# A change to a kernel

A Trainium2 kernel in raw Bass. Each change is traced through the code before it is run; then its result is given, and at the end why.

## The inputs

From the reference program:

~~~python
D_MODEL = 1024
BATCH = 1
SEQ = 256
DEPTH = 2
N_A_LAYERS = DEPTH // 2
N_B_LAYERS = DEPTH - N_A_LAYERS
N_DENSE = (DEPTH + 1) // 2
N_MOE = DEPTH // 2
D_RNN = D_MODEL
N_LRU_BLOCKS = 8
LRU_BW = D_RNN // N_LRU_BLOCKS
CONV_W = 4
LRU_C = 8.0
N_HEADS = 16
HEAD_DIM = 64
D_ATTN = N_HEADS * HEAD_DIM
Q_BLOCK = 128
D_FF = 2816
N_EXPERTS = 8
TOP_K = 2
D_EXP = 3584
EPS = 1e-6
kernel_name = "yoco_rglru_fox_moe_hybrid"
_drawn_inputs = setup_inputs
def setup_inputs(seed: int = 0) -> dict:
    key = jax.random.key(seed)
    ks = jax.random.split(key, 24)
    f32 = jnp.float32
    def nrm(k, shape, fan_in):
        return jax.random.normal(k, shape, f32) * (fan_in ** -0.5)
    x = jax.random.normal(ks[0], (BATCH, SEQ, D_MODEL), f32)
    norm_g = 1.0 + 0.02 * jax.random.normal(ks[1], (DEPTH, 2, D_MODEL), f32)
    lru_w_in = nrm(ks[2], (N_A_LAYERS, D_MODEL, 2 * D_RNN), D_MODEL)
    lru_conv_w = nrm(ks[3], (N_A_LAYERS, CONV_W, D_RNN), CONV_W)
    lru_conv_b = 0.02 * jax.random.normal(ks[4], (N_A_LAYERS, D_RNN), f32)
    lru_gate_w = nrm(ks[5], (N_A_LAYERS, 2, N_LRU_BLOCKS, LRU_BW, LRU_BW), LRU_BW)
    lru_gate_b = 0.1 * jax.random.normal(ks[6], (N_A_LAYERS, 2, D_RNN), f32)
    u = jax.random.uniform(ks[7], (N_A_LAYERS, D_RNN), f32, minval=0.9, maxval=0.999)
    s = u ** (1.0 / LRU_C)
    lru_lambda = jnp.log(s) - jnp.log1p(-s)
    lru_w_out = nrm(ks[8], (N_A_LAYERS, D_RNN, D_MODEL), D_RNN)
    kv_norm_g = 1.0 + 0.02 * jax.random.normal(ks[9], (D_MODEL,), f32)
    w_kvf = nrm(ks[10], (D_MODEL, 2 * D_ATTN + N_HEADS), D_MODEL)
    b_f = 3.0 + 0.5 * jax.random.normal(ks[11], (N_HEADS,), f32)
    fox_w_qg = nrm(ks[12], (N_B_LAYERS, D_MODEL, 2 * D_ATTN), D_MODEL)
    fox_w_o = nrm(ks[13], (N_B_LAYERS, D_ATTN, D_MODEL), D_ATTN)
    mlp_w_gu = nrm(ks[14], (N_DENSE, D_MODEL, 2 * D_FF), D_MODEL)
    mlp_w_down = nrm(ks[15], (N_DENSE, D_FF, D_MODEL), D_FF)
    moe_router = nrm(ks[16], (N_MOE, D_MODEL, N_EXPERTS), D_MODEL)
    moe_w_gu = nrm(ks[17], (N_MOE, N_EXPERTS, D_MODEL, 2 * D_EXP), D_MODEL)
    moe_w_down = nrm(ks[18], (N_MOE, N_EXPERTS, D_EXP, D_MODEL), D_EXP)
    final_norm_g = 1.0 + 0.02 * jax.random.normal(ks[19], (D_MODEL,), f32)
    return {"x": x, "norm_g": norm_g, "lru_w_in": lru_w_in, "lru_conv_w": lru_conv_w,
            "lru_conv_b": lru_conv_b, "lru_gate_w": lru_gate_w, "lru_gate_b": lru_gate_b,
            "lru_lambda": lru_lambda, "lru_w_out": lru_w_out, "kv_norm_g": kv_norm_g,
            "w_kvf": w_kvf, "b_f": b_f, "fox_w_qg": fox_w_qg, "fox_w_o": fox_w_o,
            "mlp_w_gu": mlp_w_gu, "mlp_w_down": mlp_w_down, "moe_router": moe_router,
            "moe_w_gu": moe_w_gu, "moe_w_down": moe_w_down, "final_norm_g": final_norm_g}
def setup_inputs(seed=0):
    import zlib
    import numpy as np
    out = dict(_drawn_inputs(seed))
    spreads = {}
    factors = {'kv_norm_g': 3.728, 'final_norm_g': 2.83}
    for name, (base, spread) in spreads.items():
        noise = np.random.default_rng([zlib.crc32(name.encode()), seed]).standard_normal(out[name].shape)
        drawn = base * np.exp(spread * noise) if base else spread * noise
        out[name] = __import__('jax').numpy.asarray(drawn.astype(out[name].dtype))
    for name, factor in factors.items():
        out[name] = (out[name] * factor).astype(out[name].dtype)
    return out
~~~

## The kernel

This version passes the check below. Parts that the changes do not touch are left out, as marked.

~~~python
from contextlib import ExitStack
import concourse.bass as bass
from concourse import mybir
P = 128
D = 1024
T = 256
NT = T // P
KD = D // P
NHEADS = 16
HD = D // NHEADS
D_FF = 2816
D_EXP = 3584
NE = 8
# ... lines 14 to 17 left out
UW = 2048
RAW = 6
SPL = 3
LEAD = SPL - 1
HALF = D // 2
PS = 3
U_XB, U_GB, U_OUT = 0, 4, 8
PAIRS = D_FF // (2 * P)
U_FF = 12
# ... lines 27 to 37 stand in the diff
    f32, f32r, bf16, i32 = mybir.dt.float32, mybir.dt.float32r, mybir.dt.bfloat16, mybir.dt.int32
    ALU, ACT, AX = mybir.AluOpType, mybir.ActivationFunctionType, mybir.AxisListType
    ctx = ExitStack()
    with ctx:
        def sb(name, shape, dt=f32, into=ctx):
            return into.enter_context(nc.sbuf_tensor(name, shape, dt))
        def sem(name):
            return ctx.enter_context(nc.semaphore(name))
        raw = sb("raw", [P, RAW, UW])
        w_hi = sb("w_hi", [P, SPL, UW], f32r)
        w_lo = sb("w_lo", [P, SPL, UW], f32r)
        act_hi = sb("act_hi", [P, KD, T], f32r)
        act_lo = sb("act_lo", [P, KD, T], f32r)
# ... lines 51 to 53 left out
        xs = sb("xs", [P, NT, D])
        ident = sb("ident", [P, P])
        ident_bf = sb("ident_bf", [P, P], bf16)
        ones = sb("ones", [P, T])
        upto = sb("upto", [P, P])
        before = sb("before", [P, P])
        maskf = sb("maskf", [P, P])
        mask_bf = sb("mask_bf", [P, P], bf16)
        iota = sb("iota", [P, P])
# ... lines 63 to 75 left out
        neghalf = sb("neghalf", [P, NT])
        lam_s = sb("lam_s", [P, 8, KD])
        m4ls = sb("m4ls", [P, KD])
        negmax = sb("negmax", [P, PS, NT])
        psums = sb("psums", [P, PS, NT])
        pinv = sb("pinv", [P, PS, NT])
        route = sb("route", [P, 12, NT, NE])
# ... lines 83 to 93 stand in the diff
            rc = sb("rc", [P, KD, T], f32, lru)
            gelu = sb("gelu", [P, KD, T], f32, lru)
            gate_w = sb("gate_w", [P, 2 * KD, P], f32, lru)
            i_sb = sb("i_sb", [P, 2, 2, T], f32, lru)
        th = xs[:, :, :].rearrange("p t d -> p (t d)").rearrange("p (c n) -> p c n", c=KD)
# ... lines 99 to 106 left out
            prob = sb("prob", [P, PS, 3 * P], f32, att)
            prob_T = sb("prob_T", [P, 2, 3 * P], f32, att)
        tg = th
# ... lines 110 to 124 stand in the diff
        smallw_loaded, gfin_loaded, stored = (sem(n) for n in ("smallw_loaded", "gfin_loaded", "stored"))
        blank, consts, consts_v = sem("blank"), sem("consts"), sem("consts_v")
        rows_T, cols_ready = sem("rows_T"), sem("cols_ready")
        small_hi, small_lo = sem("small_hi"), sem("small_lo")
        lam_abs, lam_exp = sem("lam_abs"), sem("lam_exp")
        sq_act, sq_dve, msq_ready, rstd_ready, xs_ready = (sem(n) for n in ("sq_act", "sq_dve", "msq_ready", "rstd_ready", "xs_ready"))
        norm_T, act_hi_done, act_lo_done = sem("norm_T"), sem("act_hi_done"), sem("act_lo_done")
        link_v = sem("link_v")
        pad_ready, xb_ready, tap0_ready, xc_ready, gates_done = (sem(n) for n in ("pad_ready", "xb_ready", "tap0_ready", "xc_ready", "gates_done"))
        sig_done, loga_ready, decay_done, bx_done, sqrt_done, gelu_done = (sem(n) for n in ("sig_done", "loga_ready", "decay_done", "bx_done", "sqrt_done", "gelu_done"))
        yl_ready, alt_hi_done, alt_lo_done, x_added = (sem(n) for n in ("yl_ready", "alt_hi_done", "alt_lo_done", "x_added"))
        silu_done, h_done, hid_hi_done, hid_lo_done = (sem(n) for n in ("silu_done", "h_done", "hid_hi_done", "hid_lo_done"))
        f_done, f_abs, f_exp, c_blank, c_ready, c_hi_done, c_lo_done, c_sel_ready = (sem(n) for n in ("f_done", "f_abs", "f_exp", "c_blank", "c_ready", "c_hi_done", "c_lo_done", "c_sel_ready"))
        k_ready, v_ready, q_ready, tg_ready = (sem(n) for n in ("k_ready", "v_ready", "q_ready", "tg_ready"))
        s_done, s_ready, p_exp, p_norm, pt_done, pt_ready, pv_done, o_ready = (sem(n) for n in ("s_done", "s_ready", "p_exp", "p_norm", "pt_done", "pt_ready", "pv_done", "o_ready"))
# ... lines 140 to 146 stand in the diff
            return w.rearrange("(k p) n -> p k n", p=P)[:, :, bass.ds(c * 256, 256)]
        def square(w, col_half, k_half):
            return w.rearrange("(k p) n -> p k n", p=P)[:, 4 * k_half:4 * k_half + 4, HALF * col_half:HALF * col_half + HALF]
# ... lines 150 to 152 left out
        e_gu = moe_w_gu[0].rearrange("e (k p) n -> e p k n", p=P)
        e_dn = moe_w_down[0].rearrange("e (k p) n -> e p k n", p=P)
# ... lines 155 to 160 left out
        def _(sp):
            def load(u, n, width, src):
                if not (isinstance(n, int) and u + RAW * n < RAW):
                    sp.wait_ge(lo_done, units(u, n) - RAW + 1)
                dst = raw[:, u % RAW, :].rearrange("p (k n) -> p k n", n=width)
# ... lines 166 to 190 left out
            for c in range(4):
                load(U_V + c, 0, HALF, square(w_kvf[:, D:2 * D], c // 2, c % 2))
            for c in range(8):
                load(U_Q + c, 0, 256, cols256(w_qg, c))
# ... lines 195 to 209 stand in the diff
                    load(U_MOE + k, J6 * j, width, src)
            with sp.Fori(0, NE) as j:
                expert(j, j, 0, JU)
            expert(NE, 0, 0, LEAD)
            sp.wait_ge(njobs_ready, 1)
            jobs = sp.value_load(njobs[0:1, 0:1], min_val=NE, max_val=2 * NE)
# ... lines 216 to 226 left out
        def _(pool):
# ... lines 228 to 242 left out
            g.affine_select(out=maskf[:], in_=maskf[:], compare_op=ALU.is_ge, fill=NEG, base=0,
                            pattern=[[-1, P]], channel_multiplier=1).then_inc(consts, 1)
            def norm_scale(n):
                pool.wait_ge(sq_act, n + 1)
                pool.wait_ge(sq_dve, n + 1)
# ... lines 248 to 265 stand in the diff
            a = nc.scalar
            def split_hi(u, n=0):
                act.wait_ge(raw_full[u % RAW], raw_count(u, n))
                if not (isinstance(n, int) and u + RAW * n < SPL):
                    act.wait_ge(unit_used, units(u, n) - SPL + 1)
                a.activation(w_hi[:, u % SPL, :], raw[:, u % RAW, :], ACT.Copy).then_inc(hi_done, 1)
            def squares(n):
                a.activation(xs[:, 0, :], x[:, 0, :], ACT.Square, accum_out=ss[:, n, 0:1]).then_inc(sq_act, 1)
            def norm_hi(m, gain, hi, lo_before=None):
                for c in range(KD):
# ... lines 276 to 280 left out
                    a.activation(hi[:, c, :], bank[c // 2][:, (c % 2) * T:(c % 2 + 1) * T], ACT.Copy,
                                 scale=cols[:, gain + c:gain + c + 1]).then_inc(act_hi_done, 1)
# ... lines 283 to 303 left out
            def decays(h):
                part = slice(4 * h, 4 * h + 4)
# ... lines 306 to 311 left out
            for k in range(U_FF):
# ... lines 313 to 338 left out
                if k in (7, 8):
                    for c in (2 * k - 14, 2 * k - 13):
                        act.wait_ge(yl_ready, c + 1)
                        a.activation(alt_hi[:, 2 * c:2 * c + 2, :], gelu[:, 2 * c:2 * c + 2, :], ACT.Copy).then_inc(alt_hi_done, 1)
# ... lines 343 to 346 left out
            norm_hi(1, R_NORM + KD, act_hi)
            split_hi(U_FF + LEAD)
            def ff_silu(u_gate, n, p, m):
# ... lines 350 to 359 stand in the diff
            split_hi(U_FF + 2 + LEAD)
            with act.Fori(0, (PAIRS - 1) // 2) as i:
                for m in (1, 2):
# ... lines 363 to 366 left out
                    act.wait_ge(unit_used, units(u, i))
# ... lines 368 to 377 left out
            for k in range(1, 13):
# ... lines 379 to 387 left out
                if k in (6, 8):
                    half = (k - 6) // 2
# ... lines 390 to 428 left out
            a.activation(alt_hi[:].rearrange("p c n -> p (c n)"), xs[:].rearrange("p t d -> p (t d)"), ACT.Copy).then_inc(xs_hi_done, 1)
            norm_hi(3, R_NORM + 3 * KD, act_hi)
            act.wait_ge(v1_ready, 1)
            for t in range(NT):
                a.activation(route[:, 5, t, :], route[:, 0, t, :], ACT.Exp, bias=rcol[:, 0, t:t + 1]).then_inc(e_ready, 1)
            def tokens_hi(j):
                for c in range(KD):
                    if c % 4 == 0:
# ... lines 437 to 471 stand in the diff
            v = nc.vector
            chain = [0]
            def link(ins):
                chain[0] += 1
                ins.then_inc(link_v, 1)
                dve.wait_ge(link_v, chain[0])
            def split_lo(u, n=0):
                dve.wait_ge(hi_done, units(u, n) + 1)
                v.tensor_tensor(w_lo[:, u % SPL, :], raw[:, u % RAW, :], w_hi[:, u % SPL, :].bitcast(f32),
                                ALU.subtract).then_inc(lo_done, 1)
            def squares(n):
                v.tensor_tensor_reduce(out=xs[:, 1, :], in0=x[:, 1, :], in1=x[:, 1, :], scale=1.0, scalar=0.0,
                                       op0=ALU.mult, op1=ALU.add, accum_out=ss[:, n, 1:2]).then_inc(sq_dve, 1)
# ... lines 485 to 506 left out
            def log_sigmoid(s, z_min, out_scale, out):
                link(v.scalar_tensor_tensor(out=s(5), in0=s(5), scalar=1.0, in1=s(3), op0=ALU.add, op1=ALU.mult))
                link(v.scalar_tensor_tensor(out=s(5), in0=s(5), scalar=-2.0, in1=z_min, op0=ALU.mult, op1=ALU.add))
                link(v.tensor_scalar(out, s(5), out_scale, None, ALU.mult))
            def add_to_x(count_sem, banks, halves=(0, 1)):
                for t in range(NT):
                    for half in halves:
                        part = x[:, t, HALF * half:HALF * half + HALF]
                        v.tensor_tensor(part, part, banks(t, half), ALU.add).then_inc(count_sem, 1)
# ... lines 516 to 521 stand in the diff
            for row in (0, 32, 64, 96):
                v.tensor_copy(head_1[row:row + NHEADS, :], ident[row:row + NHEADS, row:row + NHEADS]).then_inc(consts_v, 1)
            dve.wait_ge(rows_T, 1)
            link(v.tensor_copy(cols[:], bank[7][:, 0:R_END]))
            lam = cols[:, R_LAM:R_LAM + KD]
            v.scalar_tensor_tensor(out=lam_s[:, 0, :], in0=lam, scalar=-1.0, in1=lam, op0=ALU.mult,
# ... lines 528 to 539 left out
            def gated(c):
                part = slice(2 * c, 2 * c + 2)
                dve.wait_ge(gelu_done, c + 1)
                v.tensor_tensor(gelu[:, part, :], gelu[:, part, :], rc[:, part, :], ALU.mult).then_inc(yl_ready, 1)
            def gated_lo(c):
                part = slice(2 * c, 2 * c + 2)
                dve.wait_ge(alt_hi_done, c + 1)
                v.tensor_tensor(alt_lo[:, part, :], gelu[:, part, :], alt_hi[:, part, :].bitcast(f32), ALU.subtract).then_inc(alt_lo_done, 1)
            for k in range(U_FF):
# ... lines 549 to 563 left out
                if k in (4, 5):
                    h = k - 4
                    part = slice(4 * h, 4 * h + 4)
# ... lines 567 to 569 left out
                if k in (5, 6):
                    h = k - 5
                    part = slice(4 * h, 4 * h + 4)
# ... lines 573 to 602 left out
            dve.wait_ge(unit_used, U_OUT + 4)
# ... lines 604 to 607 left out
            norm_lo(1, R_NORM + KD, act_hi, act_lo)
            split_lo(U_FF + LEAD)
            split_lo(U_FF + 1 + LEAD)
            def ff_hid(u_up, n, p, m):
                dve.wait_ge(silu_done, p + 1)
# ... lines 613 to 621 stand in the diff
                for m in (1, 2):
                    u = U_FF + 3 * m - 1
                    split_lo(u + 1 + LEAD, i)
# ... lines 625 to 627 left out
            dve.wait_ge(unit_used, U_K)
# ... lines 629 to 669 left out
            for i in range(NHEADS + 6):
# ... lines 671 to 691 left out
                if i >= 7 and i % 2 == 1:
                    hp = (i - 7) // 2
                    dve.wait_ge(alt_hi_done, 4 + hp + 1)
                    v.scalar_tensor_tensor(out=alt_lo[:, hp, :], in0=q_T[:, hp, :], scalar=0.5, in1=alt_hi[:, hp, :].bitcast(f32),
                                           op0=ALU.mult, op1=ALU.subtract).then_inc(alt_lo_done, 1)
            for k in range(4):
                if k == 2:
                    dve.wait_ge(unit_used, U_O + 2)
                    add_to_x(x_added, lambda t, half: bank[2 * half + t][:], (0,))
                split_lo(U_O + k + LEAD)
            dve.wait_ge(unit_used, U_O + 4)
            add_to_x(x_added, lambda t, half: bank[2 * half + t][:], (1,))
            dve.wait_ge(x_added, 12)
# ... lines 705 to 711 stand in the diff
            dve.wait_ge(logits_done, 1)
            v.tensor_copy(logit_T[:], bank[4][0:NE, 0:T]).then_inc(logitT_ready, 1)
            dve.wait_ge(logits_done, 2)
            link(v.tensor_copy(both(LOG), bank[5][:, 0:NT * NE].rearrange("p (t e) -> p t e", t=NT)))
            for t in range(NT):
                last = v.max(top8[:, t, :], route[:, LOG, t, :])
            link(last)
            v.tensor_scalar(rcol[:, 0, :], top8[:, :, 0], -1.0, None, ALU.mult).then_inc(v1_ready, 1)
# ... lines 720 to 724 left out
            link(v.tensor_scalar(rcol[:, 2, :], rcol[:, 1, :], -1.0, 2.0, ALU.mult, ALU.add))
            for t in range(NT):
                last = v.scalar_tensor_tensor(out=route[:, INC, t, :], in0=route[:, INC, t, :], scalar=rcol[:, 2, t:t + 1],
                                              in1=route[:, EQ, t, :], op0=ALU.is_le, op1=ALU.mult)
            link(last)
# ... lines 730 to 756 stand in the diff
                        dve.wait_ge(tok_hi_done, KD * j + c + 4)
                    part = (slice(None), c // 2, slice((c % 2) * P, (c % 2 + 1) * P))
# ... lines 759 to 813 stand in the diff
            for t in range(NT):
                v.scalar_tensor_tensor(out=xs[:, t, :], in0=x[:, t, :], scalar=rstd[:, 4, t:t + 1], in1=gfin_bc[:],
                                       op0=ALU.mult, op1=ALU.mult).then_inc(out_ready, 1)
        @block.tensor
        def _(pe):
            t_ = nc.tensor
            def mm3(dst, l_hi, l_lo, r_hi, r_lo, start, stop):
                t_.matmul(dst, l_lo, r_hi, start=start, stop=False)
                t_.matmul(dst, l_hi, r_lo, start=False, stop=False)
                return t_.matmul(dst, l_hi, r_hi, start=False, stop=stop)
# ... lines 824 to 835 left out
            def moving_unit(u, a_hi, a_lo, k_half, dst, before_k=None):
                unit_ready(u)
                for k in range(4):
                    kk = 4 * k_half + k
# ... lines 840 to 849 left out
            def transpose_x(n):
                for t in range(NT):
                    pe.wait_ge(xs_ready, 2 * n + t + 1)
                    for c in range(KD):
                        dst = bank[c // 2][:, (c % 2) * T + t * P:(c % 2) * T + (t + 1) * P]
# ... lines 855 to 940 left out
            for i in range(NHEADS + 3):
                if i < NHEADS:
# ... lines 943 to 949 left out
                    for t in range(NT):
                        keys, queries = slice(0, P * (t + 1)), slice(P * t, P * (t + 1))
                        dst = bank[i % 2][:, P * t:P * t + P * (t + 1)]
# ... lines 953 to 1001 left out
            t_.matmul(bank[5][:, 2 * NE:3 * NE], ones[:, 0:P], m1, start=False, stop=True).then_inc(rank_done, 1)
            src_hi = alt_hi[:].rearrange("p c n -> p (c n)")
            src_lo = alt_lo[:].rearrange("p c n -> p (c n)")
            def gather():
                for c in range(KD):
                    dst = bank[6 + c // 4][:, (c % 4) * P:(c % 4 + 1) * P]
                    for t in range(NT):
                        w = slice(t * D + c * P, t * D + (c + 1) * P)
                        t_.matmul(dst, src_lo[:, w], sel[:, t, :], start=(t == 0), stop=False)
# ... lines 1011 to 1047 stand in the diff
            gather()
            keep_warm(7, 3)
            pe.wait_ge(njobs_ready, 1)
# ... lines 1051 to 1091 stand in the diff
def kernel(**inputs):
    import numpy as _np
    import concourse.bacc as _bacc
    from concourse.bass_utils import run_bass_kernel_spmd as _run
# ... lines 1096 to 1105 left out
~~~

## The check

Each version is built for the chip and then run in the instruction-level simulator with its race detector on. The run must end, and the outputs must be finite and agree with the reference within bounds. A version can fail by a data race, a semaphore race, a deadlock, NaN or inf, wrong values, a read of memory that it has not written, or a refusal by the build. The simulator fills memory that was never written with NaN and refuses most reads of bytes that still belong to an earlier tile.

## Change 1, to the kernel above

~~~diff
--- before.py
+++ after.py
@@ -27,11 +27,17 @@
 U_K = U_FF + 3 * PAIRS
 U_V, U_Q, U_G, U_O = U_K + 4, U_K + 8, U_K + 12, U_K + 16
 U_MOE = U_O + 4
-CH = D_EXP // 512
-JU = 6 * CH
+JU = 42
 J6 = JU // RAW
+NPAIR = 4
+WIDE = 1024
+G_AT, U_AT, D_AT = (0, 8, 20, 32), (4, 12, 24, 34), (16, 28, 36, 40)
+GU_UNITS, D_UNITS = (4, 4, 4, 2), (4, 4, 4, 2)
+T_AFTER = (11, 23, 33, 39)
+TOK_AFTER = 37
+ROWS = 17 * P
+PAD = 8
 R_NORM, R_KVN, R_CB, R_CW, R_GB, R_LAM, R_END = 0, 32, 40, 48, 80, 96, 104
-SLOT_COLS = 2 * NE + 1
 def yoco_kernel(nc, x_in, norm_g, lru_w_in, lru_conv_w, lru_conv_b, lru_gate_w, lru_gate_b, lru_lambda,
                 lru_w_out, kv_norm_g, w_kvf, b_f, fox_w_qg, fox_w_o, mlp_w_gu, mlp_w_down,
                 moe_router, moe_w_gu, moe_w_down, final_norm_g, out):
@@ -83,11 +89,17 @@
         top8 = sb("top8", [P, NT, 8])
         rcol = sb("rcol", [P, 4, NT])
         logit_T = sb("logit_T", [NE, T])
-        slot_of = sb("slot_of", [P, NT, SLOT_COLS])
-        gate_of = sb("gate_of", [P, NT, SLOT_COLS])
+        slot0 = sb("slot0", [P, NT])
+        pick = sb("pick", [P, 2, NT, NE])
+        row_f = sb("row_f", [P, 4, 2, NT])
+        row_i = sb("row_i", [P, 2, NT], i32)
+        prod = sb("prod", [P, 2, NT, NE])
+        gate_t = sb("gate_t", [P, 2, NT])
+        first_row = sb("first_row", [P, NT, NE])
+        zeros = sb("zeros", [P, D])
         njobs_f = sb("njobs_f", [P, 2])
         njobs = sb("njobs", [P, 1], i32)
-        gslot = sb("gslot", [P, 1])
+        sb("pad_to_64_bytes", [P, PAD])
         with ExitStack() as lru:
             xb_pad = sb("xb_pad", [P, KD, T + CONV_W - 1], f32, lru)
             xc = sb("xc", [P, KD, T], f32, lru)
@@ -110,15 +122,18 @@
         with ExitStack() as ffn:
             hid_hi = sb("hid_hi", [P, 2, 512], f32r, ffn)
             hid_lo = sb("hid_lo", [P, 2, 512], f32r, ffn)
-            silu = sb("silu", [P, 512], f32, ffn)
-            hid = sb("hid", [P, 512], f32, ffn)
-            y_hi = sb("y_hi", [P, D], f32r, ffn)
-            y_lo = sb("y_lo", [P, D], f32r, ffn)
+            silu = sb("silu", [P, WIDE], f32, ffn)
+            hid = sb("hid", [P, WIDE], f32, ffn)
+            tok = sb("tok", [P, D], f32, ffn)
+            y_sb = sb("y_sb", [P, D], f32, ffn)
             sel = sb("sel", [P, NT, P], f32r, ffn)
-            sel_g = sb("sel_g", [P, NT, P], f32, ffn)
-            sel_T = sb("sel_T", [P, T], f32r, ffn)
             gfin_bc = sb("gfin_bc", [P, D], f32, ffn)
-        bank = [ctx.enter_context(nc.psum_tensor(f"bank{i}", [P, 512], f32)) for i in range(8)]
+            gmoe_bc = sb("gmoe_bc", [P, D], f32, ffn)
+            xs_g = sb("xs_g", [P, NT, D], f32, ffn)
+        banks2 = [ctx.enter_context(nc.psum_tensor(f"bank{2 * i}_{2 * i + 1}", [P, WIDE], f32)) for i in range(4)]
+        bank = [banks2[i // 2][:, (i % 2) * 512:(i % 2 + 1) * 512] for i in range(8)]
+        tok_rows = nc.dram_tensor("tok_rows", (ROWS, D), f32, kind="Internal").ap()
+        y_rows = nc.dram_tensor("y_rows", (ROWS, D), f32, kind="Internal").ap()
         raw_full = [sem(f"raw_full{i}") for i in range(RAW)]
         hi_done, lo_done, unit_used = sem("hi_done"), sem("lo_done"), sem("unit_used")
         x_loaded, rows_loaded, bf_loaded, gatew_loaded = (sem(n) for n in ("x_loaded", "rows_loaded", "bf_loaded", "gatew_loaded"))
@@ -140,7 +155,9 @@
         logits_done, logitT_ready, v1_ready, e_ready, mask_ready, rank_done, njobs_ready = (sem(n) for n in ("logits_done", "logitT_ready", "v1_ready", "e_ready", "mask_ready", "rank_done", "njobs_ready"))
         xs_hi_done, src_ready, moe_blank = sem("xs_hi_done"), sem("src_ready"), sem("moe_blank")
         sel_built, gathered, tok_hi_done, tok_lo_done = (sem(n) for n in ("sel_built", "gathered", "tok_hi_done", "tok_lo_done"))
-        selg_T, selT_ready, yhi_done, ylo_done, scattered, moe_added = (sem(n) for n in ("selg_T", "selT_ready", "yhi_done", "ylo_done", "scattered", "moe_added"))
+        zeros_ready, tok_blank, y_blank, gmoe_loaded, xsg_ready, rows_ready, tok_sent = (sem(n) for n in ("zeros_ready", "tok_blank", "y_blank", "gmoe_loaded", "xsg_ready", "rows_ready", "tok_sent"))
+        tok_loaded, tok_T, y_free, y_stored, y_all_stored, moe_added = (sem(n) for n in ("tok_loaded", "tok_T", "y_free", "y_stored", "y_all_stored", "moe_added"))
+        y_back = [[sem(f"y_back{t}{c}") for c in range(2)] for t in range(NT)]
         e_silu, e_h, e_T, e_hid_hi, e_hid_lo = (sem(n) for n in ("e_silu", "e_h", "e_T", "e_hid_hi", "e_hid_lo"))
         out_ready = sem("out_ready")
         def cols256(w, c):
@@ -195,15 +212,16 @@
             for c in range(4):
                 load(U_O + c, 0, HALF, square(w_o, c // 2, c % 2))
             def expert_unit(e, k):
-                c, part = (0, k // 2) if k < 4 else ((k - 4) // 6 + 1, (k - 4) % 6 // 2)
-                if k >= JU - 2:
-                    c, part = CH, 2
-                half = k % 2
-                if part < 2:
-                    lo = part * D_EXP + 512 * c
-                    return e_gu[e][:, 4 * half:4 * half + 4, lo:lo + 512], 512
-                lo = 4 * (c - 1) + 2 * half
-                return e_dn[e][:, lo:lo + 2, :], D
+                for p in range(NPAIR):
+                    n = GU_UNITS[p]
+                    for at, part in ((G_AT[p], 0), (U_AT[p], D_EXP)):
+                        if at <= k < at + n:
+                            kt, width = (2, WIDE) if n == 4 else (4, 512)
+                            lo = part + WIDE * p
+                            return e_gu[e][:, kt * (k - at):kt * (k - at) + kt, lo:lo + width], width
+                    if D_AT[p] <= k < D_AT[p] + D_UNITS[p]:
+                        lo = 8 * p + 2 * (k - D_AT[p])
+                        return e_dn[e][:, lo:lo + 2, :], D
             def expert(j, e, first, last):
                 for k in range(first, last):
                     src, width = expert_unit(e, k)
@@ -248,18 +266,46 @@
                 g.tensor_scalar(msq[:, n, :], ss[:, n, :], 1.0 / D, EPS, ALU.mult, ALU.add).then_inc(msq_ready, 1)
                 pool.wait_ge(msq_ready, n + 1)
                 g.tensor_tensor(rstd[:, n, :], msq[:, n, :], neghalf[:], ALU.pow).then_inc(rstd_ready, 1)
+            g.memset(zeros[:], 0.0).then_inc(zeros_ready, 1)
             norm_scale(0)
             for j in range(KD // 2):
                 pool.wait_ge(sig_done, 4 * (j + 1))
                 part = xc[:, 2 * j:2 * j + 2, :]
                 g.tensor_tensor(part, i_sb[:, j % 2, :, :], part, ALU.mult).then_inc(bx_done, 1)
             norm_scale(1)
+            pool.wait_ge(zeros_ready, 1)
+            for b in range(ROWS // P):
+                pool.dma_start(tok_rows[b * P:(b + 1) * P, :], zeros[:]).then_inc(tok_blank, 16)
             norm_scale(2)
+            for b in range(ROWS // P):
+                pool.dma_start(y_rows[b * P:(b + 1) * P, :], zeros[:]).then_inc(y_blank, 16)
             norm_scale(3)
+            pool.dma_start(gmoe_bc[:], norm_g[1, 1].partition_broadcast(P)).then_inc(gmoe_loaded, 16)
             pool.dma_start(gfin_bc[:], final_norm_g.partition_broadcast(P)).then_inc(gfin_loaded, 16)
             pool.wait_ge(xs_hi_done, 1)
             g.tensor_tensor(alt_lo[:].rearrange("p c n -> p (c n)"), xs[:].rearrange("p t d -> p (t d)"),
                             alt_hi[:].rearrange("p c n -> p (c n)").bitcast(f32), ALU.subtract).then_inc(src_ready, 1)
+            pool.wait_ge(gmoe_loaded, 16)
+            for t in range(NT):
+                g.tensor_tensor(xs_g[:, t, :], xs[:, t, :], gmoe_bc[:], ALU.mult).then_inc(xsg_ready, 1)
+            g.memset(y_sb[:, 0:1], 0.0).then_inc(y_stored, 1)
+            pool.wait_ge(tok_blank, 16 * (ROWS // P))
+            pool.wait_ge(rows_ready, 1)
+            pool.wait_ge(xsg_ready, NT)
+            for t in range(NT):
+                for c in range(2):
+                    g.indirect_dma_start(out=tok_rows[:, :], out_offset=bass.IndirectOffsetOnAxis(ap=row_i[:, c, t:t + 1], axis=0),
+                                         in_=xs_g[:, t, :], in_offset=None).then_inc(tok_sent, 16)
+            pool.wait_ge(tok_sent, 4 * 16)
+            pool.wait_ge(njobs_ready, 1)
+            jobs = pool.value_load(njobs[0:1, 0:1], min_val=NE, max_val=2 * NE)
+            pool.wait_ge(y_stored, 16 * jobs + 1)
+            g.tensor_tensor(zeros[:, 0:2], neghalf[:], neghalf[:], ALU.add).then_inc(y_all_stored, 1)
+            pool.wait_ge(y_all_stored, 1)
+            for t in range(NT):
+                for c, into in enumerate((xs, xs_g)):
+                    g.indirect_dma_start(out=into[:, t, :], out_offset=None, in_=y_rows[:, :],
+                                         in_offset=bass.IndirectOffsetOnAxis(ap=row_i[:, c, t:t + 1], axis=0)).then_inc(y_back[t][c], 16)
             norm_scale(4)
         @block.scalar
         def _(act):
@@ -350,10 +396,10 @@
                 act.wait_ge(unit_used, units(u_gate, n) + 1)
                 if not (isinstance(p, int) and p == 0):
                     act.wait_ge(h_done, p)
-                a.activation(silu[:], bank[4 + 2 * (m % 2)][:], ACT.Silu).then_inc(silu_done, 1)
+                a.activation(silu[:, 0:512], bank[4 + 2 * (m % 2)][:], ACT.Silu).then_inc(silu_done, 1)
             def ff_hid(p, m):
                 act.wait_ge(h_done, p + 1)
-                a.activation(hid_hi[:, m % 2, :], hid[:], ACT.Copy).then_inc(hid_hi_done, 1)
+                a.activation(hid_hi[:, m % 2, :], hid[:, 0:512], ACT.Copy).then_inc(hid_hi_done, 1)
             ff_silu(U_FF, 0, 0, 0)
             split_hi(U_FF + 1 + LEAD)
             ff_hid(0, 0)
@@ -437,35 +483,41 @@
                         act.wait_ge(gathered, 2 * j + c // 4 + 1)
                     a.activation(act_hi[:, c // 2, (c % 2) * P:(c % 2 + 1) * P], bank[6 + c // 4][:, (c % 4) * P:(c % 4 + 1) * P],
                                  ACT.Copy, scale=cols[:, R_NORM + 3 * KD + c:R_NORM + 3 * KD + c + 1]).then_inc(tok_hi_done, 1)
-            def y_hi_part(j):
-                act.wait_ge(unit_used, U_MOE + JU * j)
-                act.wait_ge(selT_ready, j + 1)
-                for half in range(2):
-                    a.activation(y_hi[:, HALF * half:HALF * half + HALF], bank[half][:], ACT.Copy, scale=gslot[:, 0:1]).then_inc(yhi_done, 1)
+            def silu_pair(j, p, k):
+                act.wait_ge(unit_used, U_MOE + JU * j + k)
+                if p:
+                    act.wait_ge(e_h, NPAIR * j + p)
+                n = 256 * GU_UNITS[p]
+                a.activation(silu[:, 0:n], banks2[0][:, 0:n], ACT.Silu).then_inc(e_silu, 1)
+            def hid_hi_pair(j, p):
+                act.wait_ge(e_T, NPAIR * j + p + 1)
+                n = 256 * GU_UNITS[p]
+                a.activation(hid_hi[:].rearrange("p b n -> p (b n)")[:, 0:n], banks2[3][:, 0:n], ACT.Copy).then_inc(e_hid_hi, 1)
             tokens_hi(0)
-            act.wait_ge(moe_blank, 2)
+            act.wait_ge(tok_sent, 4 * 16)
             act.wait_ge(njobs_ready, 1)
             jobs = act.value_load(njobs[0:1, 0:1], min_val=NE, max_val=2 * NE)
             with act.Fori(0, jobs) as j:
                 for k in range(JU):
-                    c = (k - 2) // 6 if k >= 2 else 0
-                    if k == 0:
-                        y_hi_part(j)
-                    if k == 2 or (k >= 6 and k % 6 == 0 and k // 6 < CH):
-                        c = k // 6
-                        act.wait_ge(unit_used, U_MOE + JU * j + k)
-                        if c:
-                            act.wait_ge(e_h, CH * j + c)
-                        a.activation(silu[:], bank[2][:], ACT.Silu).then_inc(e_silu, 1)
-                    if (k >= 6 and k % 6 == 0) or k == JU - 3:
-                        c = k // 6 - 1 if k < JU - 3 else CH - 1
-                        act.wait_ge(e_T, CH * j + c + 1)
-                        a.activation(hid_hi[:, c % 2, :], bank[4 + c % 2][:], ACT.Copy).then_inc(e_hid_hi, 1)
-                    if k == JU - 2:
-                        tokens_hi(j + 1)
+                    for p in range(NPAIR):
+                        if k == U_AT[p]:
+                            silu_pair(j, p, k)
+                    if k == 10:
+                        act.dma_start(tok[:], tok_rows[bass.ds(P * j + P, P), :]).then_inc(tok_loaded, 16)
                     split_hi(U_MOE + k + LEAD, J6 * j)
-            y_hi_part(jobs)
-            act.wait_ge(moe_added, 4 * jobs + 4)
+                    for p in range(NPAIR):
+                        if k == T_AFTER[p] + 1:
+                            hid_hi_pair(j, p)
+                    if k == TOK_AFTER + 1:
+                        act.wait_ge(tok_T, j + 1)
+                        a.activation(act_hi[:, 0:4, :].rearrange("p c n -> p (c n)"), banks2[3][:], ACT.Copy).then_inc(tok_hi_done, 1)
+                act.wait_ge(unit_used, U_MOE + JU * j + JU)
+                act.wait_ge(y_stored, 16 * j + 1)
+                act.wait_ge(y_blank, 16 * (ROWS // P))
+                a.activation(y_sb[:], banks2[2][:], ACT.Copy).then_inc(y_free, 1)
+                act.wait_ge(y_free, j + 2)
+                act.dma_start(y_rows[bass.ds(P * j, P), :], y_sb[:]).then_inc(y_stored, 16)
+            act.wait_ge(moe_added, 2)
             squares(4)
         @block.vector
         def _(dve):
@@ -516,6 +568,8 @@
             dve.wait_ge(x_loaded, 32)
             squares(0)
             dve.wait_ge(consts, 5)
+            for e in range(NE):
+                v.memset(first_row[:, :, e:e + 1], float(P * e))
             v.tensor_copy(ident_bf[:], ident[:]).then_inc(consts_v, 1)
             v.tensor_copy(mask_bf[:], maskf[:]).then_inc(consts_v, 1)
             link(v.memset(head_1[:], 0.0))
@@ -613,9 +667,9 @@
                 dve.wait_ge(unit_used, units(u_up, n) + 1)
                 if not (isinstance(p, int) and p == 0):
                     dve.wait_ge(hid_lo_done, p)
-                v.tensor_tensor(hid[:], silu[:], bank[5 + 2 * (m % 2)][:], ALU.mult).then_inc(h_done, 1)
+                v.tensor_tensor(hid[:, 0:512], silu[:, 0:512], bank[5 + 2 * (m % 2)][:], ALU.mult).then_inc(h_done, 1)
                 dve.wait_ge(hid_hi_done, p + 1)
-                v.tensor_tensor(hid_lo[:, m % 2, :], hid[:], hid_hi[:, m % 2, :].bitcast(f32), ALU.subtract).then_inc(hid_lo_done, 1)
+                v.tensor_tensor(hid_lo[:, m % 2, :], hid[:, 0:512], hid_hi[:, m % 2, :].bitcast(f32), ALU.subtract).then_inc(hid_lo_done, 1)
             ff_hid(U_FF + 1, 0, 0, 0)
             split_lo(U_FF + 2 + LEAD)
             with dve.Fori(0, (PAIRS - 1) // 2) as i:
@@ -705,7 +759,7 @@
             squares(3)
             scale_x(3)
             norm_lo(4, R_NORM + 3 * KD, act_hi, act_lo)
-            LOG, GT, EQ, MASK, INC, EXP, GATE, OFF = range(8)
+            LOG, GT, EQ, MASK, INC, EXP, GATE, OFF, SPILL, SLOT = range(10)
             both = lambda n: route[:, n, :, :]
             def per_token(col):
                 return col.to_broadcast([P, NT, NE])
@@ -730,27 +784,42 @@
             v.tensor_tensor(both(MASK), both(INC), both(GT), ALU.add).then_inc(mask_ready, 1)
             dve.wait_ge(mask_ready, 1)
             v.tensor_scalar(both(OFF), both(MASK), 1000.0, -1000.0, ALU.mult, ALU.add)
-            v.memset(gate_of[:, :, 2 * NE:], 0.0)
-            v.memset(slot_of[:, :, 2 * NE:], -1000.0)
+            for t in range(NT):
+                last = v.tensor_tensor_scan(prod[:, 0, t, :], ones[:, 0:NE], route[:, MASK, t, :], 0.0, ALU.mult, ALU.add)
+            link(last)
+            for c in range(2):
+                last = v.scalar_tensor_tensor(out=pick[:, c, :, :], in0=prod[:, 0, :, :], scalar=float(c + 1), in1=both(MASK),
+                                              op0=ALU.is_equal, op1=ALU.mult)
+            link(last)
+            dve.wait_ge(rank_done, 1)
+            rank = bank[5][:, 0:NT * NE].rearrange("p (t e) -> p t e", t=NT)
+            link(v.tensor_tensor(slot0[:].rearrange("p (t o) -> p t o", o=1), route[:, OFF, :, 0:1], rank[:, :, 0:1], ALU.add))
+            for t in range(NT):
+                last = v.tensor_scalar(sel[:, t, :], iota[:], slot0[:, t:t + 1], None, ALU.is_equal)
+            last.then_inc(sel_built, 1)
+            v.tensor_scalar(route[:, SPILL, :, :], rank, float(P), float(P * (NE - 1)), ALU.is_ge, ALU.mult)
+            link(v.tensor_tensor(route[:, SLOT, :, :], first_row[:], rank, ALU.add))
+            link(v.tensor_tensor(route[:, SLOT, :, :], route[:, SLOT, :, :], route[:, SPILL, :, :], ALU.add))
+            for c in range(2):
+                last = v.tensor_tensor(prod[:, c, :, :], pick[:, c, :, :], route[:, SLOT, :, :], ALU.mult)
+            link(last)
+            link(v.tensor_reduce(row_f[:, 0, :, :], prod[:], AX.X, ALU.add))
+            v.tensor_copy(row_i[:], row_f[:, 0, :, :]).then_inc(rows_ready, 1)
+            link(v.tensor_reduce(njobs_f[:, 0:1], bank[5][:, NT * NE:NT * NE + NE], AX.X, ALU.max))
+            link(v.tensor_scalar(njobs_f[:, 1:2], njobs_f[:, 0:1], float(P), float(NE), ALU.is_gt, ALU.mult))
+            v.tensor_scalar(njobs[:], njobs_f[:, 1:2], float(NE), None, ALU.add).then_inc(njobs_ready, 1)
+            v.memset(banks2[2][:], 0.0).then_inc(y_free, 1)
             dve.wait_ge(e_ready, 2)
             link(v.tensor_tensor(both(GATE), both(EXP), both(MASK), ALU.mult))
             link(v.tensor_reduce(rcol[:, 3, :], both(GATE), AX.X, ALU.add))
             link(v.reciprocal(rcol[:, 1, :], rcol[:, 3, :]))
-            for t in range(NT):
-                for first in (0, NE):
-                    v.tensor_scalar(gate_of[:, t, first:first + NE], route[:, GATE, t, :], rcol[:, 1, t:t + 1], None, ALU.mult)
-            dve.wait_ge(rank_done, 1)
-            link(v.tensor_tensor(slot_of[:, :, 0:NE], both(OFF), bank[5][:, 0:NT * NE].rearrange("p (t e) -> p t e", t=NT), ALU.add))
-            link(v.tensor_scalar(slot_of[:, :, NE:2 * NE], slot_of[:, :, 0:NE], float(P), None, ALU.subtract))
-            link(v.tensor_reduce(njobs_f[:, 0:1], bank[5][:, NT * NE:NT * NE + NE], AX.X, ALU.max))
-            link(v.tensor_scalar(njobs_f[:, 1:2], njobs_f[:, 0:1], float(P), float(NE), ALU.is_gt, ALU.mult))
-            v.tensor_scalar(njobs[:], njobs_f[:, 1:2], float(NE), None, ALU.add).then_inc(njobs_ready, 1)
-            def build_sel(j):
-                for t in range(NT):
-                    slot, gate = slot_of[:, t, bass.ds(j, 1)], gate_of[:, t, bass.ds(j, 1)]
-                    v.tensor_scalar(sel[:, t, :], iota[:], slot, None, ALU.is_equal)
-                    last = v.tensor_scalar(sel_g[:, t, :], iota[:], slot, gate, ALU.is_equal, ALU.mult)
-                last.then_inc(sel_built, 1)
+            for c in range(2):
+                last = v.tensor_tensor(prod[:, c, :, :], pick[:, c, :, :], both(GATE), ALU.mult)
+            link(last)
+            link(v.tensor_reduce(row_f[:, 1, :, :], prod[:], AX.X, ALU.add))
+            for c in range(2):
+                last = v.tensor_tensor(gate_t[:, c, :], row_f[:, 1, c, :], rcol[:, 1, :], ALU.mult)
+            link(last)
             def tokens_lo(j):
                 for c in range(KD):
                     if c % 4 == 0:
@@ -759,55 +828,38 @@
                     v.scalar_tensor_tensor(out=act_lo[part], in0=bank[6 + c // 4][:, (c % 4) * P:(c % 4 + 1) * P],
                                            scalar=cols[:, R_NORM + 3 * KD + c:R_NORM + 3 * KD + c + 1],
                                            in1=act_hi[part].bitcast(f32), op0=ALU.mult, op1=ALU.subtract).then_inc(tok_lo_done, 1)
-            def y_lo_part(j):
-                for half in range(2):
-                    dve.wait_ge(yhi_done, 2 * j + half + 1)
-                    cut = slice(HALF * half, HALF * half + HALF)
-                    v.scalar_tensor_tensor(out=y_lo[:, cut], in0=bank[half][:], scalar=gslot[:, 0:1],
-                                           in1=y_hi[:, cut].bitcast(f32), op0=ALU.mult, op1=ALU.subtract).then_inc(ylo_done, 1)
-            def add_scattered(j):
-                for half in range(2):
-                    for t in range(NT):
-                        dve.wait_ge(scattered, 4 * j + 2 * half + t + 1)
-                        part = x[:, t, HALF * half:HALF * half + HALF]
-                        v.tensor_tensor(part, part, bank[4 + 2 * half + t][:], ALU.add).then_inc(moe_added, 1)
-            build_sel(0)
-            v.memset(sel_T[:].bitcast(i32), 0)
-            v.memset(gslot[:], 0.0).then_inc(selT_ready, 1)
-            v.memset(bank[0][:], 0.0).then_inc(moe_blank, 1)
-            v.memset(bank[1][:], 0.0).then_inc(moe_blank, 1)
             tokens_lo(0)
             jobs = dve.value_load(njobs[0:1, 0:1], min_val=NE, max_val=2 * NE)
             with dve.Fori(0, jobs) as j:
                 for k in range(JU):
-                    if k == 0:
-                        y_lo_part(j)
-                    if k == 4 or (k >= 8 and k % 6 == 2 and k // 6 < CH):
-                        c = 0 if k == 4 else k // 6
-                        dve.wait_ge(e_silu, CH * j + c + 1)
-                        dve.wait_ge(unit_used, U_MOE + JU * j + k)
-                        if c:
-                            dve.wait_ge(e_T, CH * j + c)
-                        v.tensor_tensor(hid[:], silu[:], bank[3][:], ALU.mult).then_inc(e_h, 1)
-                    if k == 5:
-                        add_scattered(j)
-                    if (k >= 6 and k % 6 == 0) or k == JU - 3:
-                        c = k // 6 - 1 if k < JU - 3 else CH - 1
-                        dve.wait_ge(e_hid_hi, CH * j + c + 1)
-                        v.tensor_tensor(hid_lo[:, c % 2, :], bank[4 + c % 2][:], hid_hi[:, c % 2, :].bitcast(f32),
-                                        ALU.subtract).then_inc(e_hid_lo, 1)
-                    if k == 9:
-                        dve.wait_ge(selg_T, j + 1)
-                        v.tensor_reduce(gslot[:], bank[6][:, 0:T], AX.X, ALU.add)
-                        v.tensor_scalar(sel_T[:], bank[6][:, 0:T], 0.0, None, ALU.is_gt).then_inc(selT_ready, 1)
-                    if k == 20:
-                        build_sel(j + 1)
-                    if k == JU - 2:
-                        tokens_lo(j + 1)
+                    for p in range(NPAIR):
+                        if k == U_AT[p] + GU_UNITS[p]:
+                            dve.wait_ge(e_silu, NPAIR * j + p + 1)
+                            dve.wait_ge(unit_used, U_MOE + JU * j + k)
+                            if p:
+                                dve.wait_ge(e_T, NPAIR * j + p)
+                            n = 256 * GU_UNITS[p]
+                            v.tensor_tensor(hid[:, 0:n], silu[:, 0:n], banks2[1][:, 0:n], ALU.mult).then_inc(e_h, 1)
                     split_lo(U_MOE + k + LEAD, J6 * j)
-            y_lo_part(jobs)
-            add_scattered(jobs)
-            dve.wait_ge(moe_added, 4 * jobs + 4)
+                    for p in range(NPAIR):
+                        if k == T_AFTER[p] + 1:
+                            dve.wait_ge(e_hid_hi, NPAIR * j + p + 1)
+                            n = 256 * GU_UNITS[p]
+                            v.tensor_tensor(hid_lo[:].rearrange("p b n -> p (b n)")[:, 0:n], banks2[3][:, 0:n],
+                                            hid_hi[:].rearrange("p b n -> p (b n)")[:, 0:n].bitcast(f32), ALU.subtract).then_inc(e_hid_lo, 1)
+                    if k == TOK_AFTER + 1:
+                        dve.wait_ge(tok_hi_done, KD + j + 1)
+                        v.tensor_tensor(act_lo[:, 0:4, :].rearrange("p c n -> p (c n)"), banks2[3][:],
+                                        act_hi[:, 0:4, :].rearrange("p c n -> p (c n)").bitcast(f32), ALU.subtract).then_inc(tok_lo_done, 1)
+            for t in range(NT):
+                for c, back in enumerate((xs, xs_g)):
+                    dve.wait_ge(y_back[t][c], 16)
+                    last = v.scalar_tensor_tensor(out=x[:, t, :], in0=back[:, t, :], scalar=gate_t[:, c, t:t + 1], in1=x[:, t, :],
+                                                  op0=ALU.mult, op1=ALU.add)
+                    if c == 0:
+                        link(last)
+                last.then_inc(moe_added, 2 if t == 0 else 1)
+            dve.wait_ge(moe_added, 3)
             squares(4)
             dve.wait_ge(rstd_ready, 5)
             dve.wait_ge(gfin_loaded, 16)
@@ -1011,37 +1063,41 @@
                         last = t_.matmul(dst, src_hi[:, w], sel[:, t, :], start=False, stop=(t == NT - 1))
                     if c % 4 == 3:
                         last.then_inc(gathered, 1)
-            def scatter(j):
-                pe.wait_ge(ylo_done, 2 * j + 2)
-                for half in range(2):
-                    w = slice(HALF * half, HALF * half + HALF)
-                    for t in range(NT):
-                        dst = bank[4 + 2 * half + t][:]
-                        t_.matmul(dst, sel_T[:, t * P:(t + 1) * P], y_lo[:, w], start=True, stop=False)
-                        t_.matmul(dst, sel_T[:, t * P:(t + 1) * P], y_hi[:, w], start=False, stop=True).then_inc(scattered, 1)
-            def expert_in(u, n, dst, k_half):
+            def expert_in(u, n, i, p, dst):
                 unit_ready(u, n)
-                for k in range(4):
-                    kk = 4 * k_half + k
+                kt = 2 if GU_UNITS[p] == 4 else 4
+                width = 2048 // kt
+                for k in range(kt):
+                    kk = kt * i + k
                     s = (slice(None), kk // 2, slice((kk % 2) * P, (kk % 2 + 1) * P))
-                    w = slice(k * 512, k * 512 + 512)
-                    last = mm3(dst[:], act_hi[s], act_lo[s], w_hi[:, u % SPL, w], w_lo[:, u % SPL, w], kk == 0, kk == KD - 1)
+                    for half in range(width // 512):
+                        w = slice(k * width + half * 512, k * width + half * 512 + 512)
+                        last = mm3(dst[half], act_hi[s], act_lo[s], w_hi[:, u % SPL, w], w_lo[:, u % SPL, w], kk == 0, kk == KD - 1)
                 last.then_inc(unit_used, 1)
-            def expert_out(u, n, c, k_half):
+            def expert_out(u, n, i, p):
                 unit_ready(u, n)
                 for k in range(2):
-                    h = slice((2 * k_half + k) * P, (2 * k_half + k + 1) * P)
+                    h = (slice(None), (2 * i + k) // 4, slice((2 * i + k) % 4 * P, (2 * i + k) % 4 * P + P))
                     for half in range(2):
                         w = slice(k * D + half * HALF, k * D + half * HALF + HALF)
-                        first, final = c == 0 and k_half == 0 and k == 0, c == CH - 1 and k_half == 1 and k == 1
-                        last = mm3(bank[half][:], hid_hi[:, c % 2, h], hid_lo[:, c % 2, h],
-                                   w_hi[:, u % SPL, w], w_lo[:, u % SPL, w], first, final)
+                        first, final = p == 0 and i == 0 and k == 0, p == NPAIR - 1 and i == 1 and k == 1
+                        last = mm3(bank[4 + half], hid_hi[h], hid_lo[h], w_hi[:, u % SPL, w], w_lo[:, u % SPL, w], first, final)
                 last.then_inc(unit_used, 1)
-            def hidden_T(j, c):
-                pe.wait_ge(e_h, CH * j + c + 1)
-                for n in range(4):
-                    last = t_.transpose(bank[4 + c % 2][:, n * P:(n + 1) * P], hid[:, n * P:(n + 1) * P], ident[:])
+            def hidden_T(j, p):
+                pe.wait_ge(e_h, NPAIR * j + p + 1)
+                if p == NPAIR - 1:
+                    pe.wait_ge(tok_lo_done, KD + j + 1)
+                elif p:
+                    pe.wait_ge(e_hid_lo, NPAIR * j + p)
+                for n in range(2 * GU_UNITS[p]):
+                    last = t_.transpose(banks2[3][:, n * P:(n + 1) * P], hid[:, n * P:(n + 1) * P], ident[:])
                 last.then_inc(e_T, 1)
+            def tokens_T(j):
+                pe.wait_ge(tok_loaded, 16 * j + 16)
+                pe.wait_ge(e_hid_lo, NPAIR * j + NPAIR - 1)
+                for n in range(KD):
+                    last = t_.transpose(banks2[3][:, n * P:(n + 1) * P], tok[:, n * P:(n + 1) * P], ident[:])
+                last.then_inc(tok_T, 1)
             pe.wait_ge(src_ready, 1)
             keep_warm(5)
             pe.wait_ge(sel_built, 1)
@@ -1051,41 +1107,30 @@
             jobs = pe.value_load(njobs[0:1, 0:1], min_val=NE, max_val=2 * NE)
             with pe.Fori(0, jobs) as j:
                 n = J6 * j
-                pe.wait_ge(tok_lo_done, KD * j + 4)
-                for c in range(CH):
-                    u = U_MOE + (6 * c - 2 if c else 0)
-                    if c:
-                        pe.wait_ge(e_silu, CH * j + c)
-                    expert_in(u, n, bank[2], 0)
-                    if c == 0:
-                        pe.wait_ge(tok_lo_done, KD * j + KD)
-                    expert_in(u + 1, n, bank[2], 1)
-                    if c == 1:
-                        pe.wait_ge(moe_added, 4 * j + 4)
-                    if c:
-                        hidden_T(j, c - 1)
-                    expert_in(u + 2, n, bank[3], 0)
-                    expert_in(u + 3, n, bank[3], 1)
-                    if c == 0:
-                        scatter(j)
-                    if c == 1:
-                        for t in range(NT):
-                            last = t_.transpose(bank[6][:, t * P:(t + 1) * P], sel_g[:, t, :], ident[:])
-                        last.then_inc(selg_T, 1)
-                    if c:
-                        pe.wait_ge(e_hid_lo, CH * j + c)
-                        expert_out(u + 4, n, c - 1, 0)
-                        if c == CH - 1:
-                            hidden_T(j, c)
-                            pe.wait_ge(sel_built, j + 2)
-                            pe.wait_ge(selT_ready, j + 2)
-                            gather()
-                        expert_out(u + 5, n, c - 1, 1)
-                pe.wait_ge(e_hid_lo, CH * j + CH)
-                expert_out(U_MOE + JU - 2, n, CH - 1, 0)
-                expert_out(U_MOE + JU - 1, n, CH - 1, 1)
-            pe.wait_ge(tok_lo_done, KD * jobs + KD)
-            scatter(jobs)
+                pe.wait_ge(tok_lo_done, j + 4)
+                for k in range(JU):
+                    u = U_MOE + k
+                    if k == 2:
+                        pe.wait_ge(tok_lo_done, j + KD)
+                    for p in range(NPAIR):
+                        if k == G_AT[p] and p:
+                            pe.wait_ge(e_silu, NPAIR * j + p)
+                        if k == U_AT[p] and p:
+                            pe.wait_ge(e_h, NPAIR * j + p)
+                        if k == D_AT[p]:
+                            pe.wait_ge(e_hid_lo, NPAIR * j + p + 1)
+                            if p == 0:
+                                pe.wait_ge(y_free, j + 1)
+                        if G_AT[p] <= k < G_AT[p] + GU_UNITS[p]:
+                            expert_in(u, n, k - G_AT[p], p, (bank[0], bank[1]))
+                        if U_AT[p] <= k < U_AT[p] + GU_UNITS[p]:
+                            expert_in(u, n, k - U_AT[p], p, (bank[2], bank[3]))
+                        if D_AT[p] <= k < D_AT[p] + D_UNITS[p]:
+                            expert_out(u, n, k - D_AT[p], p)
+                        if k == T_AFTER[p]:
+                            hidden_T(j, p)
+                    if k == TOK_AFTER:
+                        tokens_T(j)
 _INS = ["x", "norm_g", "lru_w_in", "lru_conv_w", "lru_conv_b", "lru_gate_w", "lru_gate_b", "lru_lambda", "lru_w_out",
         "kv_norm_g", "w_kvf", "b_f", "fox_w_qg", "fox_w_o", "mlp_w_gu", "mlp_w_down", "moe_router", "moe_w_gu",
         "moe_w_down", "final_norm_g"]
~~~

### Trace

1. The diff, in order:
   - Constants: JU=42, the unit tables G_AT, U_AT and D_AT, and ROWS=17*128.
   - SBUF: `slot_of`, `gate_of` and `gslot` go. `pick`, `row_f`, `row_i`, `prod`, `gate_t`, `first_row` and `zeros` come. In `ffn`, `silu` and `hid` widen to 1024, `tok`, `y_sb`, `gmoe_bc` and `xs_g` come, and `sel_g`, `sel_T`, `y_hi` and `y_lo` go.
   - PSUM becomes four pairs; `bank[i]` is a slice of a pair. DRAM gains `tok_rows` and `y_rows`.
   - `expert_unit` is reordered.
   - Pool: zero fills, `xs_g`, indirect scatter, indirect gather.
   - ACT: pairwise silu/hid_hi, token load, y store.
   - DVE: routing into rows, pair loop, final combine.
   - PE: pair schedule, `tokens_T`; `scatter` goes.

2. Unit tables. Gates take 0-3, 8-11, 20-23, 32-33. Ups take 4-7, 12-15, 24-27, 34-35. Downs take 16-19, 28-31, 36-39, 40-41. All of 0..41 appear once. Old JU was 6*7=42, so J6=7, 42%3=0, and the slots match. Pair 3 uses kt=4, width 512, columns 3072..3583; `expert_in` computes the same kt=2048//512. Down blocks reach 24+2+1=27, the last of 28. The stop flag falls at p=3, i=1, k=1, the last matmul of unit 41, once for bank 4 and once for bank 5. Sound.

3. Space. `ffn` is now 4+4+4+4+4+4+1+4+4+8 = 41 KiB. The printed `lru` buffers are about 8.1+8+8+8+8+4 = 44 KiB, so that region does not grow. The main area gains about 4 KiB for `zeros`, plus small tiles. The full total cannot be formed because allocations are left out.

4. Does reused `ffn` memory still belong to attention when `gmoe_bc` lands? The load follows `norm_scale(3)`, which waits for `sq_act` and `sq_dve` of 4; DVE's `squares(3)` follows `dve.wait_ge(x_added, 12)`, after the output projection. `xs_g` and `y_sb` are written later still. The dense layer's `silu[:, 0:512]` and `hid[:, 0:512]` follow the recurrent layer. Closed.

5. Routing. The scan gives the running expert count; `is_equal` c+1 times MASK picks one expert per choice. Row = 128e + rank + 896*(rank>=128). For e=2, rank=130: 256+130+896=1282=128*10+2, job 10, slot 2. The largest row lies below 16*128. Is SPILL unlinked before its read? The following `link` waits on a later DVE instruction, and the Trainium skill states VectorE is strict FIFO. `prod` is rewritten for the gates after a linked reduce; `row_i` is never rewritten. Each tensor_tensor has only `rank` from PSUM.

6. Token rows. Pool waits `tok_blank` 272, `rows_ready` 1 and `xsg_ready` 2, then issues four scatters. Their rows are distinct by construction: different tokens of one expert get different ranks, and a token's choices differ in expert. ACT waits `tok_sent` 64, the full count, before its first load. The last load at j=15 takes rows 2048..2175, inside 2176. Unused rows are zero. `tok` at j+1 is refilled after ACT waited `tok_T` j+1, so the earlier transposes are done.

7. PE loop at j=0, by hand. The start waits `tok_lo_done` 4; units 0,1 use kk 0..3; k=2 waits 8. ACT at k=4 waits four used units, silu 1. DVE at k=8 multiplies, `e_h` 1. PE after 11 transposes; ACT and DVE at k=12 split after `split_hi(14)`, which needs only 12 used units. PE at 16 waits `e_hid_lo` 1 and `y_free` 1. Pairs 1 and 2 follow: `e_h` 2 from DVE k=16 before PE 23, and `e_h` 3 from k=28 before PE 33. Unit 36 waits `e_hid_lo` 3, delivered at k=34. `tokens_T` follows 37; ACT and DVE at 38 answer; `hidden_T(3)` after 39 waits `e_h` 4 and `tok_lo_done` 9; unit 40 was split at k=38. No cycle.

8. Is j=1's opening wait, `tok_lo_done` 5, too weak? Alone it is met early, yet `hidden_T(0, 3)` already waited for 9. For j=15 the prior trip waited for 8+14+1=23, so all tokens are in place. `act_hi` is rewritten after unit 35 is finished, since `tok_T` comes from PE after it.

9. PSUM reuse. Banks 0/1 at p>0 wait `e_silu`; banks 2/3 wait `e_h`; for p=0 of the next trip, `hidden_T(3)` waited for `e_h` 4j+4, which implies the silu. Banks 6/7 pass from transposes to ACT, then DVE through `e_hid_hi`, then back through `e_hid_lo` or `tok_lo_done`; pair 3 is covered by the wait at D_AT[3]. `hid_hi` of pair p is rewritten after `e_T` p+1, which PE raises after the preceding downs.

10. Banks 4/5: DVE's memset follows its own rank reads. Could PE's `keep_warm(5)` write bank 4 or 5 then? Its body is left out; rank in bank 5 is read during that time, so it should not be 5, but bank 4 is not settled by the printed lines.

11. y path. `y_free` is 1 after the memset and j+2 after copy j, so each wait is exact. `y_stored` starts with Pool's +1, and ACT waits 16j+1: 1, 17, ..., 241 at j=15, always the complete count. The Trainium skill advises a DMA semaphore be 0 at first use and waits be multiples of 16; here it is 1. The count remains exact because every earlier increment is required. With jobs=8, Pool waits 129, all stores. `zeros[:, 0:2]` is rewritten after the y fills, through ACT's `y_blank` 272 wait.

12. Combine. Each gather has its own `y_back` semaphore. `xs_g` as scatter source was released by `tok_sent` 64. The two updates of `x` for one t are linked. ACT's `moe_added` 2 needs t=0 alone; it then reads x[:,0] and overwrites xs[:,0], already consumed. DVE waits 3 before xs[:,1].

13. Nothing followed to a failure. The riskiest access is indirect traffic through DRAM, closed by `act.wait_ge(tok_sent, 4 * 16)` and `pool.wait_ge(y_stored, 16 * jobs + 1)`. Left open are the mixed increments on `y_stored`, the unseen keep-warm bank and the space total. The forecast is a pass.

Verdict before the run: it passes the check (chance of passing: 77 in 100).

### Result

The version passed the check. It also gave the right result on a Trainium2 chip.

## Why change 1 passed

A near version failed with a data race:

~~~text
RaceCondition: Single-core race (core 0)
READ(njobs) without proper synchronization with prior op WRITE(njobs) which is DVE instruction #407, but this READ is only synchronized with DVE instructions through #404.
Prior Instruction I-2632 : DVE TensorScalarPtr wait:S[link_v]>=77 out=[dt.int32@njobs_set:[[1, 128], [1, 1]]] in=[dt.float32@njobs_f_set+1:[[2, 128], [1, 1]], 8] op0=AluOpType.add reverse0=False op1=AluOpType.bypass reverse1=False apply_transpose=False is_tensor_scalar_addr=False is_scalar_tensor_tensor=False is_tensor_tensor_scan=False negate_second_output=False  update:S[njobs_ready]++1
[cut]
~~~

From that version to this one:

~~~diff
--- before.py
+++ after.py
@@ -156,5 +156,5 @@
         xs_hi_done, src_ready, moe_blank = sem("xs_hi_done"), sem("src_ready"), sem("moe_blank")
         sel_built, gathered, tok_hi_done, tok_lo_done = (sem(n) for n in ("sel_built", "gathered", "tok_hi_done", "tok_lo_done"))
-        zeros_ready, tok_blank, gmoe_loaded, xsg_ready, rows_ready, tok_sent = (sem(n) for n in ("zeros_ready", "tok_blank", "gmoe_loaded", "xsg_ready", "rows_ready", "tok_sent"))
+        zeros_ready, tok_blank, y_blank, gmoe_loaded, xsg_ready, rows_ready, tok_sent = (sem(n) for n in ("zeros_ready", "tok_blank", "y_blank", "gmoe_loaded", "xsg_ready", "rows_ready", "tok_sent"))
         tok_loaded, tok_T, y_free, y_stored, y_all_stored, moe_added = (sem(n) for n in ("tok_loaded", "tok_T", "y_free", "y_stored", "y_all_stored", "moe_added"))
         y_back = [[sem(f"y_back{t}{c}") for c in range(2)] for t in range(NT)]
@@ -278,4 +278,6 @@
                 pool.dma_start(tok_rows[b * P:(b + 1) * P, :], zeros[:]).then_inc(tok_blank, 16)
             norm_scale(2)
+            for b in range(ROWS // P):
+                pool.dma_start(y_rows[b * P:(b + 1) * P, :], zeros[:]).then_inc(y_blank, 16)
             norm_scale(3)
             pool.dma_start(gmoe_bc[:], norm_g[1, 1].partition_broadcast(P)).then_inc(gmoe_loaded, 16)
@@ -296,4 +298,5 @@
                                          in_=xs_g[:, t, :], in_offset=None).then_inc(tok_sent, 16)
             pool.wait_ge(tok_sent, 4 * 16)
+            pool.wait_ge(njobs_ready, 1)
             jobs = pool.value_load(njobs[0:1, 0:1], min_val=NE, max_val=2 * NE)
             pool.wait_ge(y_stored, 16 * jobs + 1)
@@ -511,4 +514,5 @@
                 act.wait_ge(unit_used, U_MOE + JU * j + JU)
                 act.wait_ge(y_stored, 16 * j + 1)
+                act.wait_ge(y_blank, 16 * (ROWS // P))
                 a.activation(y_sb[:], banks2[2][:], ACT.Copy).then_inc(y_free, 1)
                 act.wait_ge(y_free, j + 2)
~~~

The easiest place to break was Pool's read of the job count. DVE writes `njobs` after it signals `rows_ready`: `v.tensor_copy(row_i[:], row_f[:, 0, :, :]).then_inc(rows_ready, 1)` is followed by a reduce, a compare and then `v.tensor_scalar(njobs[:], ...).then_inc(njobs_ready, 1)`. A wait on `rows_ready` therefore covers DVE only up to `row_i`. `pool.wait_ge(njobs_ready, 1)` directly before `pool.value_load(njobs[0:1, 0:1], ...)` covers the rest.

The near version lacks that wait. Its message names WRITE(njobs), DVE #407, updating `njobs_ready`, and a READ synchronized only through #404. By printed order #404 is likely the `row_i` copy, three instructions earlier. Pool's two waits after `rows_ready`, `xsg_ready` and `tok_sent`, count Pool's own products and scatters and add no later DVE progress. The message cuts off before identifying the reader; among the differing lines, Pool's `value_load` is the one that fits.

The rule comes from the message and the code: a read of what another engine writes needs a wait on an increment that cannot come before the write completes, such as the write's own or that of a later compute instruction of the same engine. A stale value would make `16 * jobs + 1` meaningless, so gathers could start before the stores end (not run).

The near version also lacked the zero fill of `y_rows` and `y_blank`; no run shows what that alone would cause.

The trace in hindsight. The pass was forecast, but the trace never asked whether Pool may read `njobs`: step 11 takes jobs=8 and Pool's wait for 129 as given, and step 13 names `tok_sent` and `y_stored` as the closing lines. The `njobs_ready` wait, the only one protecting that count, is not mentioned, so the deciding risk went unexamined.

The counts hold: 272 for the 17 fills of 16 each, 241 at ACT's `y_stored` wait at j=15, 23 for `tok_lo_done`. Steps 3 and 10 rested partly on left-out lines. The result settles the space total, the bank of `keep_warm(5)` and the mixed `y_stored` increments as far as the check and one chip run go.

To carry over. When an added engine loads a register from memory that another engine writes, check that its wait is for an increment that cannot come before that write completes, such as the write's own or that of a later compute instruction of the writing engine. An earlier signal from the same writer, such as `rows_ready` here, does not cover it.
